# A change to a kernel

A Trainium2 kernel in raw Bass. Each change is traced through the code before it is run; then its result is given, and at the end why.

## The inputs

From the reference program:

~~~python
D_MODEL = 2048
BATCH = 1
SEQ = 512
DEPTH = 1
DEC_BATCH = 8
DEC_SEQ = 1
PAST_LEN = 4096
PAGE_SIZE = 128
A_HEADS = 8
A_WIDTH = D_MODEL // 2
A_HEAD_DIM = A_WIDTH // A_HEADS
SGU_CHUNK = 128
B_HEADS = 4
B_VAL_WIDTH = D_MODEL - A_WIDTH
B_VAL_DIM = B_VAL_WIDTH // B_HEADS
B_KEY_DIM = B_VAL_DIM // 2
B_KEY_WIDTH = B_HEADS * B_KEY_DIM
GATE_RANK = 16
GATE_TAU = 16.0
GLA_CHUNK = 64
MIX_WIDTH = A_WIDTH + B_VAL_WIDTH
IN_SIZES = (2 * A_WIDTH, B_KEY_WIDTH, B_KEY_WIDTH, B_VAL_WIDTH, B_VAL_WIDTH, GATE_RANK)
IN_COLS = 2 * A_WIDTH + 2 * B_KEY_WIDTH + 2 * B_VAL_WIDTH + GATE_RANK
IN_SPLITS = [2 * A_WIDTH, 2 * A_WIDTH + B_KEY_WIDTH, 2 * A_WIDTH + 2 * B_KEY_WIDTH,
             2 * A_WIDTH + 2 * B_KEY_WIDTH + B_VAL_WIDTH, 2 * A_WIDTH + 2 * B_KEY_WIDTH + 2 * B_VAL_WIDTH]
MEM_LEN = 256
X_HEADS = 4
X_HEAD_DIM = D_MODEL // X_HEADS
N_KEYS = 128
N_EXPERTS = N_KEYS * N_KEYS
PEER_HEADS = 8
PEER_QDIM = 256
PEER_HALF = PEER_QDIM // 2
PEER_TOPK = 16
def setup_inputs(seed: int = 0) -> dict:
    key = jax.random.key(seed)
    ks = jax.random.split(key, 32)
    def nrm(k, shape, scale):
        return jax.random.normal(k, shape, dtype=jnp.float32) * scale
    def gain(k, shape):
        return 1.0 + nrm(k, shape, 0.05)
    L = DEPTH
    return {
        "x_prompt": nrm(ks[0], (BATCH, SEQ, D_MODEL), 1.0),
        "x_sample": nrm(ks[1], (DEC_BATCH, DEC_SEQ, D_MODEL), 1.0),
        "mem_prompt": nrm(ks[2], (BATCH, MEM_LEN, D_MODEL), 1.0),
        "cache_mem_k": nrm(ks[3], (L, DEC_BATCH, MEM_LEN, X_HEADS, X_HEAD_DIM), 1.0),
        "cache_mem_v": nrm(ks[4], (L, DEC_BATCH, MEM_LEN, X_HEADS, X_HEAD_DIM), 1.0),
        "state_gla": nrm(ks[5], (L, DEC_BATCH, B_HEADS, B_KEY_DIM, B_VAL_DIM), 0.1),
        "g_mix": gain(ks[6], (L, D_MODEL)),
        "w_in": nrm(ks[7], (L, D_MODEL, IN_COLS), D_MODEL ** -0.5),
        "w_alpha": nrm(ks[8], (L, GATE_RANK, B_KEY_WIDTH), GATE_RANK ** -0.5),
        "b_alpha": nrm(ks[9], (L, B_KEY_WIDTH), 0.1),
        "w_s": nrm(ks[10], (L, A_HEADS, SGU_CHUNK, SGU_CHUNK), SGU_CHUNK ** -0.5),
        "b_s": gain(ks[11], (L, A_HEADS, SGU_CHUNK)),
        "g_sgu": gain(ks[12], (L, A_HEADS, A_HEAD_DIM)),
        "g_gla": gain(ks[13], (L, B_HEADS, B_VAL_DIM)),
        "w_out": nrm(ks[14], (L, MIX_WIDTH, D_MODEL), MIX_WIDTH ** -0.5),
        "g_mem": gain(ks[15], (L, D_MODEL)),
        "w_xk": nrm(ks[16], (L, D_MODEL, D_MODEL), D_MODEL ** -0.5),
        "w_xv": nrm(ks[17], (L, D_MODEL, D_MODEL), D_MODEL ** -0.5),
        "g_xq": gain(ks[18], (L, D_MODEL)),
        "w_xq": nrm(ks[19], (L, D_MODEL, D_MODEL), D_MODEL ** -0.5),
        "w_xo": nrm(ks[20], (L, D_MODEL, D_MODEL), D_MODEL ** -0.5),
        "g_ffn": gain(ks[21], (L, D_MODEL)),
        "w_pq": nrm(ks[22], (L, D_MODEL, PEER_HEADS * PEER_QDIM), D_MODEL ** -0.5),
        "sub_keys": nrm(ks[23], (L, PEER_HEADS, 2, N_KEYS, PEER_HALF), PEER_HALF ** -0.5),
        "u_emb": nrm(ks[24], (L, N_EXPERTS, D_MODEL), D_MODEL ** -0.5),
        "v_emb": nrm(ks[25], (L, N_EXPERTS, D_MODEL), 0.5),
        "g_final": gain(ks[26], (D_MODEL,)),
    }
def setup_inputs(seed=0):
    import zlib
    import numpy as np
    out = dict(_drawn_inputs(seed))
    spreads = {}
    factors = {}
    for name, (base, spread) in spreads.items():
        noise = np.random.default_rng([zlib.crc32(name.encode()), seed]).standard_normal(out[name].shape)
        drawn = base * np.exp(spread * noise) if base else spread * noise
        out[name] = __import__('jax').numpy.asarray(drawn.astype(out[name].dtype))
    for name, factor in factors.items():
        out[name] = (out[name] * factor).astype(out[name].dtype)
    return out
~~~

## The kernel

This version passes the check below. Parts that the changes do not touch are left out, as marked.

~~~python
from contextlib import ExitStack
import numpy as np
import concourse.bass as bass
from concourse import mybir
F32 = mybir.dt.float32
U32 = mybir.dt.uint32
ALU = mybir.AluOpType
ACT = mybir.ActivationFunctionType
AX = mybir.AxisListType.X
P = 128
EPS = 1e-6
TAU = 16.0
SUB = 32
REF = 15
NEG = -3.0e38
class Chain:
    def __init__(self, eng, sem):
        self.eng, self.sem, self.base, self.local = eng, sem, 0, 0
    def link(self, ins):
        ins.then_inc(self.sem, 1)
        self.local += 1
        self.eng.wait_ge(self.sem, self.base + self.local)
    def enter(self, i, per):
        state = (self.base, self.local, per)
        self.base, self.local = i * per + (self.base + self.local), 0
        return state
    def leave(self, state, count):
        assert self.local == state[2], (self.local, state[2])
        self.base, self.local = state[0], state[1] + count * state[2]
def program(nc, x_prompt, x_sample, mem_prompt, cache_mem_k, cache_mem_v, state_gla, g_mix, w_in, w_alpha,
# ... lines 31 to 33 left out
    D = x_prompt.shape[2]
    TP = x_prompt.shape[1]
    TS = x_sample.shape[0]
    T = TP + TS
    HALF = T // 2
    KD = D // P
    NT = TP // P
    M = mem_prompt.shape[1]
    AH = w_s.shape[1]
    BH = state_gla.shape[2]
    BV = state_gla.shape[4]
    NV = BV // P
# ... lines 46 to 48 left out
    PH = sub_keys.shape[1]
    TOPK = 16
    E = PH * TOPK
    RANK = w_alpha.shape[1]
    NSUB = P // SUB
    KF = sum(NT * SUB * (i + 1) for i in range(NSUB))
    assert NT == 4 and KD == 16 and TS == 8 and E == P and T % 2 == 0
    with ExitStack() as ctx:
        def sb(name, shape, dt=F32):
            return ctx.enter_context(nc.sbuf_tensor(name, shape, dt))
        def sem(name):
# ... lines 60 to 66 stand in the diff
        ra = sb("ra", [P, 8192])
        rowbuf = ra[:, :].rearrange("p (s d) -> p s d", s=4)
        varow = ra[:, 0:4096].rearrange("p (r c) -> p r c", r=NT)
        vrow = ra[:, 4096:8192].rearrange("p (r c) -> p r c", r=NT)
        kTm = ra[:, 0:4096].rearrange("p (k m) -> p k m", k=KD)
        vmr = ra[:, 4096:8192].rearrange("p (a d) -> p a d", a=2)
        srow = sb("srow", [TS, 2048 + 512])
        vas, vbs, kss = srow[:, 0:1024], srow[:, 1024:2048], srow[:, 2048:2560]
        rq = sb("rq", [P, 3 * BH * T])
        qT = rq[:, 0:BH * T].rearrange("p (h t) -> p h t", h=BH)
        kT = rq[:, BH * T:2 * BH * T].rearrange("p (h t) -> p h t", h=BH)
        G = rq[:, 2 * BH * T:3 * BH * T].rearrange("p (h t) -> p h t", h=BH)
        memT = mT[:, :, 0:M]
        wring = sb("wring", [P, 2, KD, P])
        stg = sb("stg", [P, 2, T])
        rstdB = sb("rstdB", [P, 2, HALF])
        sq = sb("sq", [P, 2, T])
        ident = sb("ident", [P, P])
# ... lines 85 to 87 left out
        bsB = sb("bsB", [P, AH, P])
        gsguB = sb("gsguB", [P, AH * P])
# ... lines 90 to 96 left out
        epsT = sb("epsT", [P, 1])
        ss = sb("ss", [P, 16])
        rs = sb("rs", [P, 16])
# ... lines 100 to 114 left out
        kf_i, at = [], 0
# ... lines 116 to 123 left out
        on = hflat[:, GS0 + BV:GS0 + BV + NT * BV].rearrange("p (r v) -> p r v", r=NT)
# ... lines 125 to 133 left out
        assert SN0 + 192 <= KD * T
        pT = [rq[:, 4096 + a * 1024:4096 + (a + 1) * 1024].rearrange("p (m t) -> p m t", m=2) for a in range(2)]
        kv_ring = [rq[:, a * D:(a + 1) * D] for a in range(2)]
        qmask = [stg[0:TS, 0, 0:512], stg[0:TS, 1, 0:512], sq[0:TS, 0, 0:512], sq[0:TS, 1, 0:512]]
        wsf = wsT[:, :, :].rearrange("p h c -> p (h c)")
        sS = wsf[:, 0:64].rearrange("p (m h b) -> p m h b", m=2, h=XH)
        ssc = wsf[:, 64:72].rearrange("p (m h) -> p m h", m=2)
        pS = wsf[0:XH * TS, 128:128 + M]
        pST = wsf[:, 384:448].rearrange("p (m c) -> p m c", m=2)
        xhf = xh[:, :, :, :].rearrange("p a k t -> p (a k t)")
# ... lines 144 to 162 stand in the diff
        sv, si, sif = work(32), work(32, U32), work(32)
        ts, pos, posi, posj = work(TOPK), work(TOPK, U32), work(TOPK, U32), work(TOPK, U32)
        pif, pjf, pa, pb = work(TOPK), work(TOPK), work(TOPK), work(TOPK)
        ex, jota, jint = work(TOPK), work(TOPK), work(TOPK, mybir.dt.int32)
# ... lines 167 to 173 stand in the diff
        kT_scr = nc.dram_tensor("kT_scratch", [KD, P, M], F32, kind="Internal").ap()
        x_scr = nc.dram_tensor("x_scratch", [T, D], F32, kind="Internal").ap()
        S = {}
        def s(name):
            if name not in S:
                S[name] = sem(name)
            return S[name]
        block = ctx.enter_context(nc.Block())
        xk0, xv0, in0, out0, xq0, xo0, pq0 = 0, 16, 32, 72, 88, 104, 120
        stages = [(w_xk, xk0, 16), (w_xv, xv0, 16), (w_in, in0, 40), (w_out, out0, 16), (w_xq, xq0, 16),
                  (w_xo, xo0, 16), (w_pq, pq0, 16)]
        def pe_product(eng, i, slot, b0, moving, width):
            eng.wait_ge(s(f"w_loaded{slot}"), i * 16 + (b0 // 2 + 1) * 16)
            eng.wait_ge(s("product_read"), i * 2 + (b0 + slot + 1))
            for k in range(KD):
                if width == T:
                    for a in range(2):
                        mm = eng.matmul(pg[slot][:, a, 0:HALF], wring[:, slot, k], moving[:, k, a * HALF:(a + 1) * HALF],
                                        start=(k == 0), stop=(k == KD - 1))
                else:
                    mm = eng.matmul(pg[slot][:, 0, 0:width], wring[:, slot, k], moving[:, k, 0:width],
                                    start=(k == 0), stop=(k == KD - 1))
            mm.then_inc(s("product_done"), 1)
        def await_product(eng, i, slot, b0):
            eng.wait_ge(s("product_done"), i * 2 + (b0 + slot + 1))
        item_rows = [P, P, P, P, P, P, TS]
        @block.sync
        def _(eng):
# ... lines 202 to 207 left out
            def load_weights(w, b0, count, first):
                wv = w[0, :, 0:count * P].rearrange("(k p) (n c) -> n p k c", p=P, c=P)
                start = 0
                if first:
                    start = 1
                    for slot in range(2):
                        eng.dma_start(wring[:, slot], wv[slot]).then_inc(s(f"w_loaded{slot}"), 16)
                    for item in range(4, 7):
                        load_rows(item)
                with eng.Fori(start, count // 2) as i:
                    for slot in range(2):
                        eng.wait_ge(s("product_done"), i * 2 + (b0 + slot - 1))
                        eng.dma_start(wring[:, slot], wv[i * 2 + slot]).then_inc(s(f"w_loaded{slot}"), 16)
            for a, g in enumerate((g_mix, g_mem, g_xq, g_ffn)):
                eng.dma_start(stg[a * KD:(a + 1) * KD, 0, 0:P], g[0].rearrange("(k p) -> k p", p=P)).then_inc(s("gains_loaded"), 16)
            eng.dma_start(stg[4 * KD:4 * KD + BH, 0, 0:P], b_alpha[0].rearrange("(k p) -> k p", p=P)).then_inc(s("gains_loaded"), 16)
            eng.dma_start(stg[4 * KD + BH:NG, 0, 0:P], g_gla[0].rearrange("h (v p) -> (h v) p", p=P)).then_inc(s("gains_loaded"), 16)
            for item in range(4):
                load_rows(item)
            first = True
            for n, (w, b0, count) in enumerate(stages):
# ... lines 229 to 243 stand in the diff
            def passed():
                eng.sem_inc(s("pool_passed"), 1)
            eng.dma_start(hflat[:, 0:AH * P].rearrange("p (h c) -> p h c", h=AH),
                          w_s[0].rearrange("h t s -> t h s")).then_inc(s("ws_loaded"), 16)
# ... lines 248 to 253 stand in the diff
            eng.affine_select(out=tri[:, :], in_=tri[:, :], compare_op=ALU.is_ge, fill=0.0, base=0,
                              pattern=[[1, P]], channel_multiplier=-1).then_inc(s("masks_ready"), 1)
            eng.affine_select(out=e8[:, :, :], in_=e8[:, :, :], compare_op=ALU.not_equal, fill=1.0, base=0,
                              pattern=[[1, TS], [-1, TS]], channel_multiplier=0).then_inc(s("masks_ready"), 1)
            eng.wait_ge(s("ws_loaded"), 16)
            wsrow = hflat[:, 0:AH * P].rearrange("p (h c) -> p h c", h=AH)
            eng.affine_select(out=wsrow, in_=wsrow, compare_op=ALU.is_ge, fill=0.0, base=0,
                              pattern=[[0, AH], [-1, P]], channel_multiplier=1).then_inc(s("ws_masked"), 1)
            eng.dma_start(bsB[:, :, :].rearrange("p h c -> p (h c)"),
                          b_s[0].rearrange("h c -> (h c)").partition_broadcast(P)).then_inc(s("consts_loaded"), 16)
            eng.dma_start(gsguB[:, :], g_sgu[0].rearrange("h c -> (h c)").partition_broadcast(P)).then_inc(s("consts_loaded"), 16)
# ... lines 265 to 270 left out
            for kv, dst in enumerate((mem_k_out, mem_v_out)):
                rows = dst[0, 0].rearrange("(a m) h d -> m a (h d)", a=2).rearrange("m a (n c) -> n m a c", c=P)
                with eng.Fori(0, KD // 2) as i:
                    for slot in range(2):
                        if kv == 0:
                            eng.wait_ge(s("product_read"), i * 2 + (xk0 + slot + 3))
                            passed()
                            eng.dma_start(kT_scr[i * 2 + slot], stg[:, slot, 0:M]).then_inc(s(f"kT_stored{slot}"), 16)
# ... lines 279 to 323 left out
            for n in range(4 * NT + 4):
# ... lines 325 to 327 left out
                eng.dma_start(x_scr[r * P:r * P + rows, c * 512:(c + 1) * 512],
                              xst[n % 2][0:rows]).then_inc(s(f"x_stored{n % 2}"), 16)
            for a in range(2):
                eng.wait_ge(s(f"x_stored{a}"), 16 * (2 * NT + 2))
            eng.dma_start(gffnB, g_ffn[0].partition_broadcast(P)).then_inc(s("peer_consts"), 16)
# ... lines 333 to 350 stand in the diff
                            eng.wait_ge(s("u_used"), r * E + g * 8 + (c0 + c + 1))
                            passed()
                            eng.indirect_dma_start(urow[c], None, u_emb[0], bass.IndirectOffsetOnAxis(ap=idx8[:, c0 + c:c0 + c + 1], axis=0)
                                                   ).then_inc(s(f"u_loaded{c}"), 16)
                            eng.wait_ge(s("v_used"), r * E + g * 8 + (c0 + c + 1))
# ... lines 356 to 362 stand in the diff
                eng.indirect_dma_start(urow[c], None, u_emb[0], bass.IndirectOffsetOnAxis(ap=idxS[:, t:t + 1], axis=0)
                                       ).then_inc(s(f"u_loaded{c}"), 16)
                eng.wait_ge(s("v_used"), NT * E + t + 1)
                eng.indirect_dma_start(vexp[c], None, v_emb[0], bass.IndirectOffsetOnAxis(ap=idxS[:, t:t + 1], axis=0)
                                       ).then_inc(s(f"v_loaded{c}"), 16)
# ... lines 368 to 371 left out
        def _(eng):
            def turn(out, src, n):
                return eng.transpose(out, src, ident[0:n, 0:n])
            def product_loop(b0, count, moving, width, after=None):
                with eng.Fori(0, count // 2) as i:
                    for slot in range(2):
                        pe_product(eng, i, slot, b0, moving, width)
                    if after:
                        after(i)
            def norm_sum(n):
                def add(i, a, start):
# ... lines 383 to 399 left out
            eng.sem_inc(s("v_used"), 4)
# ... lines 401 to 621 left out
            eng.wait_ge(s("product_read"), 2 + pq0)
            norm_sum(2)
            for n in range(4 * NT + 4):
# ... lines 625 to 627 left out
                for a in range(4):
                    k = 4 * c + a
                    src = xT[:, k, r * P:(r + 1) * P] if r < NT else xT[:, k, TP:T]
                    mm = turn(pt[2 + n % 2][0:(P if r < NT else TS), a * P:(a + 1) * P], src, P)
                mm.then_inc(s("xrow_turned"), 1)
            eng.wait_ge(s("xrow_staged"), 4 * NT + 4)
            for n in range(4):
                eng.wait_ge(s("keys_loaded"), 64)
                if n >= 2:
                    eng.wait_ge(s("keys_read"), n - 1)
                for a in range(4):
# ... lines 639 to 679 stand in the diff
            for t in range(TS):
                eng.wait_ge(s("hmask_ready"), t + 1)
                for c in range(4):
                    mm = eng.matmul(pt[c][:, :], ones[0:TS, :], ystage[0:TS, c * 512:(c + 1) * 512], start=True, stop=True)
                mm.then_inc(s("hB_done"), 1)
                c = t % 4
                eng.wait_ge(s("diag_ready"), NT * E + t + 1)
                eng.wait_ge(s(f"v_loaded{c}"), (NT * E // 4 + t // 4 + 1) * 16)
                for d in range(4):
                    mm = eng.matmul(acc(d)[0:TS], wmask[c], vexp[c][:, d * 512:(d + 1) * 512], start=False, stop=True,
                                    skip_group_check=True)
                mm.then_inc(s("v_used"), 1)
        @block.vector
        def _(eng):
            ch = Chain(eng, s("dve_chain"))
            for name, n in (("product_read", 2), ("head_out", 2), ("sstate_read", 1), ("cache_used0", 1),
                            ("cache_used1", 1), ("u_used", 4), ("y_ready", 1), ("head_selected", 1)):
                eng.sem_inc(s(name), n)
            eng.memset(ones[:, :], 1.0).then_inc(s("ones_ready"), 1)
            eng.memset(epsT[:, :], EPS).then_inc(s("ones_ready"), 1)
# ... lines 700 to 736 left out
                        eng.tensor_copy(stg[:, slot, 0:M], pg[slot][:, 0, 0:M]).then_inc(s("product_read"), 1)
# ... lines 738 to 744 left out
            def read_loop(b0, count, ins_of, before=None):
                with eng.Fori(0, count // 2) as i:
                    for slot in range(2):
                        await_product(eng, i, slot, b0)
                        if before:
                            before(i, slot)
                        ins_of(i * 2 + slot, slot).then_inc(s("product_read"), 1)
# ... lines 752 to 757 left out
            prod = [pg[a][:, :, 0:HALF] for a in range(2)]
# ... lines 759 to 874 left out
            with eng.Fori(0, TS // 2) as i:
                for a in range(2):
# ... lines 877 to 880 left out
                    for h in range(BH):
                        ins = eng.scalar_tensor_tensor(stin[a][:, h, :], stin[a][:, h, :], ea[:, h, bass.ds(i * 2 + a, 1)],
# ... lines 883 to 888 left out
            for h in range(BH):
                for v in range(NV):
                    m = mT[:, AH + h * NV + v, TP:T]
                    ins = eng.scalar_tensor_tensor(m, oS[:, h, v, :], col_gla[:, h * NV + v:h * NV + v + 1], m, ALU.mult, ALU.mult)
# ... lines 893 to 901 left out
            for u in range(XH * NT):
# ... lines 903 to 908 left out
                eng.tensor_scalar(stg[:, a, 0:M], stg[:, a, 0:M], rs[:, 4 + a:5 + a], None, ALU.mult).then_inc(s("p_ready"), 1)
            eng.wait_ge(s("qs_copied"), 1)
            eng.wait_ge(s("p_turned"), XH * NT)
            with eng.Fori(0, TS) as b:
                st = ch.enter(b, 0)
                eng.wait_ge(s("qB_done"), b + 1)
                for c in range(4):
                    ins = eng.tensor_scalar(qmask[c], srow[0:TS, c * 512:(c + 1) * 512], ident[0:TS, bass.ds(b, 1)], None,
                                            ALU.mult)
                ins.then_inc(s("qmask_ready"), 1)
                eng.wait_ge(s("qB_done"), b + 2)
                for a in range(2):
                    eng.wait_ge(s(f"cache_loaded{a}"), b * 16 + 16)
                    for h in range(XH):
                        keys = kv_ring[a][:, h * XD:(h + 1) * XD]
                        ins = eng.tensor_tensor_reduce(keys, keys, pt[h], 1.0, 0.0, ALU.mult, ALU.add, ssc[:, a, h:h + 1])
                    ins.then_inc(s(f"cache_used{a}"), 1)
# ... lines 926 to 928 left out
            ch.leave(st, TS)
            NS = XH * TS
            eng.wait_ge(s("ss_turned"), 1)
            ch.link(eng.tensor_reduce(ss[0:NS, 4:5], pt[0][0:NS, 0:M], AX, ALU.max))
            eng.tensor_scalar(ss[0:NS, 6:7], ss[0:NS, 4:5], -1.0, None, ALU.mult).then_inc(s("p_max"), 1)
            eng.wait_ge(s("pS_exp"), 1)
            ch.link(eng.reciprocal(rs[0:NS, 4:5], ss[0:NS, 8:9]))
            eng.tensor_scalar(pS, pS, rs[0:NS, 4:5], None, ALU.mult).then_inc(s("pS_ready"), 1)
# ... lines 937 to 1043 stand in the diff
                eng.tensor_tensor_reduce(urow[c], urow[c], pt4[:, :, :].rearrange("p a d -> p (a d)"), 1.0, 0.0, ALU.mult,
                                         ALU.add, act4[:, c:c + 1]).then_inc(s("u_used"), 1)
            eng.wait_ge(s("y_squared"), NT + 1)
            ch.link(eng.tensor_tensor(ss[0:TS, 3:4], ss[0:TS, 1:2], ss[0:TS, 2:3], ALU.add))
            eng.sem_inc(s("y_summed"), 1)
            finish(TS, NT)
        @block.scalar
        def _(eng):
            ch = Chain(eng, s("act_chain"))
            act = eng.activation
            for name, n in (("memrow_ready", 2), ("val_read", 2), ("os_read", 1), ("oxs_read", 1), ("sc_copied", 1), ("act_read", 4)):
                eng.sem_inc(s(name), n)
            eng.wait_ge(s("ones_ready"), 3)
            for item in range(2):
                eng.wait_ge(s(f"rows_loaded{item}"), 16)
                ch.link(act(hflat[:, 2048:4096], rowbuf[:, item, :], ACT.Square, accum_out=ss[:, item:item + 1]))
                act(ss[:, item:item + 1], ss[:, item:item + 1], ACT.Sqrt, bias=epsT[:, :], scale=1.0 / D).then_inc(s("mem_root"), 1)
            for b0 in (xk0, xv0):
                with eng.Fori(0, KD // 2) as i:
                    for slot in range(2):
                        eng.wait_ge(s("mem_turned"), i * 2 + (b0 + slot + 3))
                        eng.wait_ge(s(f"memrow_stored{slot}"), i * 16 + (b0 // 2 + 1) * 16)
                        eng.copy(rq[:, slot * M:(slot + 1) * M], pt[slot][:, 0:M]).then_inc(s("memrow_ready"), 1)
            def norm_squares(n):
                with eng.Fori(0, KD // 2) as i:
                    for a in range(2):
                        eng.wait_ge(s("sq_used"), i * 2 + (n * KD + a + 1))
                        act(sq[:, a, :], xT[:, i * 2 + a, :], ACT.Square).then_inc(s("sq_ready"), 1)
# ... lines 1072 to 1079 left out
            def value_rows(i, a, first, rows, srows):
                eng.wait_ge(s("val_turned"), i * 2 + (first + a + 3))
                at = bass.ds((i * 2 + a) * P, P)
# ... lines 1083 to 1106 left out
            with eng.Fori(0, BH) as j:
# ... lines 1108 to 1115 left out
                for r in range(NT):
                    ins = act(on[:, r, :], pt[2 + r // 2][:, (r % 2) * BV:(r % 2 + 1) * BV], ACT.Square,
                              accum_out=ss[:, r:r + 1])
# ... lines 1119 to 1148 left out
            def out_rows(h):
                for k in range(XK):
                    n = h * XK + k
                    eng.wait_ge(s("xo_done"), n + 1)
                    eng.copy(hT[:, n, 0:TP], pg[(n % 4) // 2][:, n % 2, :]).then_inc(s("xo_read"), 1)
# ... lines 1154 to 1162 left out
            eng.copy(srow[0:TS, 0:D].rearrange("p (a d) -> p a d", a=4), pt4[0:TS]).then_inc(s("qs_copied"), 1)
            NS = XH * TS
            eng.wait_ge(s("p_max"), XH * NT + 1)
            act(pS, pt[0][0:NS, 0:M], ACT.Exp, bias=ss[0:NS, 6:7], accum_out=ss[0:NS, 8:9]).then_inc(s("pS_exp"), 1)
            eng.wait_ge(s("pS_turned"), 1)
            eng.copy(pST, pt[1][:, 0:2 * NS].rearrange("p (m c) -> p m c", m=2)).then_inc(s("pST_ready"), 1)
            with eng.Fori(0, TS) as b:
                eng.wait_ge(s("oxs_done"), b + 2)
                eng.copy(hT[:, :, bass.ds(b + TP, 1)], pt[2][:, 0:KD].unsqueeze(2)).then_inc(s("oxs_read"), 1)
            eng.wait_ge(s("product_read"), 2 + pq0)
            norm_squares(2)
            for n in range(4 * NT + 4):
                rows = P if n // 4 < NT else TS
                eng.wait_ge(s("xrow_turned"), n + 1)
                if n >= 2:
                    eng.wait_ge(s(f"x_stored{n % 2}"), 16 * (n // 2))
                eng.copy(xst[n % 2][0:rows], pt[2 + n % 2][0:rows]).then_inc(s("xrow_staged"), 1)
# ... lines 1180 to 1227 stand in the diff
                act(g4[:, c:c + 1], act4[:, c:c + 1], ACT.Gelu_apprx_tanh).then_inc(s("act_read"), 1)
                eng.wait_ge(s("act_read"), NT * E + t + 5)
# ... lines 1230 to 1236 stand in the diff
_OUTS = [(1, 512, 2048), (8, 1, 2048), (1, 1, 256, 4, 512), (1, 1, 256, 4, 512), (1, 1, 4, 128, 256),
         (1, 8, 4, 128, 256), (1, 1, 128, 8, 128), (1, 8, 1, 8, 128)]
def kernel(**inputs):
    import concourse.bacc as _bacc
    from concourse.bass_utils import run_bass_kernel_spmd as _run
    nc = _bacc.Bacc("TRN2", target_bir_lowering=False, num_devices=1)
    arrays, args = {}, []
    for name in _INS:
        a = np.ascontiguousarray(inputs[name])
        arrays[f"in_{name}_dram"] = a
        args.append(nc.dram_tensor(f"in_{name}_dram", a.shape, mybir.dt.from_np(a.dtype), kind="ExternalInput").ap())
    for i, shape in enumerate(_OUTS):
# ... lines 1249 to 1252 left out
~~~

## The check

Each version is built for the chip and then run in the instruction-level simulator with its race detector on. The run must end, and the outputs must be finite and agree with the reference within bounds. A version can fail by a data race, a semaphore race, a deadlock, NaN or inf, wrong values, a read of memory that it has not written, or a refusal by the build. The simulator fills memory that was never written with NaN and refuses most reads of bytes that still belong to an earlier tile. The race detector takes semaphore waits and drains, with what follows from them, as order. Queue order serves between TensorE's matmuls and transposes, except in the row-tile case below; on another engine it does not order a compute instruction's write after an earlier compute instruction's read, whatever the distance. It also counts as data races, when nothing orders them, two engines on one PSUM bank and 32-partition quadrant, reads included; two matmuls from different row tiles of one tiling mode into one bank and quadrant; and two Pool instructions in which different Q7 cores both read or both write the same 16 partitions, the cores being counted from each operand's start partition. A wait on an engine's compute instruction covers its earlier compute instructions. Most reads of SBUF or PSUM bytes last written under another tensor's name are refused, padding included.

## Change 1, to the kernel above

~~~diff
--- before.py
+++ after.py
@@ -60,7 +60,8 @@
             return ctx.enter_context(nc.semaphore(name))
         xh = sb("xh", [P, 2, KD, T])
         xT, hT = xh[:, 0], xh[:, 1]
-        mT = sb("mT", [P, KD, T])
+        mflat = sb("mT", [P, KD * T + (NT + 1) * P - T])
+        mT = mflat[:, 0:KD * T].rearrange("p (k t) -> p k t", k=KD)
         m2 = mT[:, :, :].rearrange("p k (a t) -> p k a t", a=2)
         x2 = xh[:, 0].rearrange("p k (a t) -> p k a t", a=2)
         hflat = xh[:, 1].rearrange("p k t -> p (k t)")
@@ -144,19 +145,22 @@
         urow = [xhf[:, c * D:(c + 1) * D] for c in range(4)]
         vexp = [xhf[:, (4 + c) * D:(5 + c) * D] for c in range(4)]
         skT = ra[:, 0:D].rearrange("p (n c) -> p n c", n=2 * PH)
-        xrow, ystage, hrow = (ra[:, a * D:(a + 1) * D] for a in (1, 2, 3))
+        xrow, ystage = ra[:, D:2 * D], ra[:, 2 * D:3 * D]
+        hrow = [ra[:, 3 * D:4 * D], rq[:, 2 * D:3 * D]]
         skr = ra[:, 3 * D:4 * D].rearrange("p (n c) -> p n c", n=2 * PH)
         xst = [ra[:, D + a * 512:D + (a + 1) * 512] for a in range(2)]
         gffnB, gfinB = rq[:, 0:D], rq[:, D:2 * D]
-        wf = wring[:, :, :, :].rearrange("p a k c -> p (a k c)")
-        at = [0]
+        pools = [[gsguB[:, :], AH * P], [bsB[:, :, :].rearrange("p h c -> p (h c)"), AH * P], [wsf, AH * P],
+                 [stg[:, :, :].rearrange("p a t -> p (a t)"), 2 * T]]
         def work(n, dt=F32):
-            ap = wf[:, at[0]:at[0] + n]
-            at[0] += n
+            pool = next(p for p in pools if p[1] >= n)
+            pool[1] -= n
+            ap = pool[0][:, pool[1]:pool[1] + n]
             return ap if dt == F32 else ap.bitcast(dt)
         diag = [work(P) for _ in range(4)]
-        idx_all, idx8, idxS = work(E, U32), work(8, U32), work(TS, U32)
-        gate_all, idxf_all, gateS = work(E), work(E), work(TS)
+        idx_all, gate_all = [work(E, U32) for _ in range(2)], [work(E) for _ in range(2)]
+        idx8, idxS = work(8, U32), work(TS, U32)
+        idxf, gateS = work(E), work(TS)
         sc, sc2, cand, cand2 = work(2 * P), work(2 * P), work(2 * P), work(2 * P)
         onehot = work(2 * P)
         qs = work(2 * P)
@@ -167,7 +171,6 @@
         act4, g4, w4 = work(4), work(4), work(4)
         ntop, esum, erec = work(1), work(1), work(1)
         wmask = [work(TS) for _ in range(4)]
-        assert at[0] <= 2 * KD * P
         pg = [ctx.enter_context(nc.psum_tensor(f"pg{i}", [P, 2, 512], F32)) for i in range(2)]
         pt4 = ctx.enter_context(nc.psum_tensor("pt4", [P, 4, 512], F32))
         pt = [pt4[:, i] for i in range(4)]
@@ -229,15 +232,19 @@
                 load_weights(w, b0, count, first)
                 first = False
             eng.sem_inc(s("y_stored"), 16)
+            def load_xrow(r):
+                n = P if r < NT else TS
+                eng.dma_start(xrow[0:n], x_scr[r * P:r * P + n, :]).then_inc(s("xrow_loaded"), 16)
+            for a in range(2):
+                eng.wait_ge(s(f"x_stored{a}"), 16 * (2 * NT + 2))
+            load_xrow(0)
             for r in range(NT + 1):
-                n = P if r < NT else TS
-                for a in range(2):
-                    eng.wait_ge(s(f"x_stored{a}"), 16 * (2 * NT + 2))
-                eng.wait_ge(s("y_ready"), r + 1)
-                eng.dma_start(xrow[0:n], x_scr[r * P:r * P + n, :]).then_inc(s("xrow_loaded"), 16)
+                if r < NT:
+                    eng.wait_ge(s("acc_started"), 4 * (r + 1))
+                    load_xrow(r + 1)
                 eng.wait_ge(s("y_ready"), r + 2)
                 dst = y_prompt[0, r * P:(r + 1) * P, :] if r < NT else y_sample[:, 0, :]
-                eng.dma_start(dst, ystage[0:n]).then_inc(s("y_stored"), 16)
+                eng.dma_start(dst, ystage[0:(P if r < NT else TS)]).then_inc(s("y_stored"), 16)
             eng.wait_ge(s("y_stored"), 16 * (NT + 2))
         @block.gpsimd
         def _(eng):
@@ -248,6 +255,7 @@
             eng.memset(ident[:, :], 0.0).then_inc(s("pool_set"), 1)
             eng.memset(tri[:, :], 1.0).then_inc(s("pool_set"), 1)
             eng.memset(e8[:, :, :], 0.0).then_inc(s("pool_set"), 1)
+            eng.memset(mflat[:, KD * T:], 0.0)
             eng.wait_ge(s("pool_set"), 3)
             eng.affine_select(out=ident[:, :], in_=ident[:, :], compare_op=ALU.not_equal, fill=1.0, base=0,
                               pattern=[[-1, P]], channel_multiplier=1).then_inc(s("masks_ready"), 1)
@@ -333,18 +341,17 @@
             eng.dma_start(gfinB, g_final.partition_broadcast(P)).then_inc(s("peer_consts"), 16)
             for h in range(0, 16, 4):
                 eng.dma_start(skr[:, h:h + 4, :], sub_keys[0].rearrange("h c n d -> n (h c) d")[:, h:h + 4, :]).then_inc(s("keys_loaded"), 16)
-            eng.wait_ge(s("product_read"), 2 + pq0 + 16)
             eng.iota(jint, pattern=[[1, TOPK]], base=0, channel_multiplier=0
                      ).then_inc(s("iota_made"), 1)
-            with eng.Fori(0, NT) as r:
-                eng.wait_ge(s("picks_ready"), r + 1)
+            def gather_tile(r, p):
+                eng.wait_ge(s("head_selected"), r * PH + (PH + 1))
                 passed()
                 with eng.Fori(0, E // 8) as g:
                     for half in range(2):
                         c0 = half * 4
                         eng.wait_ge(s("u_used"), r * E + g * 8 + (c0 + 1))
                         eng.wait_ge(s("v_used"), r * E + g * 8 + (c0 + 1))
-                        eng.tensor_copy(idx8[:, c0:c0 + 4], idx_all[:, bass.ds(g * 8 + c0, 4)]).then_inc(s("idx_copied"), 1)
+                        eng.tensor_copy(idx8[:, c0:c0 + 4], idx_all[p][:, bass.ds(g * 8 + c0, 4)]).then_inc(s("idx_copied"), 1)
                         for c in range(4):
                             if c == 0:
                                 eng.wait_ge(s("idx_copied"), r * (E // 4) + g * 2 + (half + 1))
@@ -356,7 +363,11 @@
                             passed()
                             eng.indirect_dma_start(vexp[c], None, v_emb[0], bass.IndirectOffsetOnAxis(ap=idx8[:, c0 + c:c0 + c + 1], axis=0)
                                                    ).then_inc(s(f"v_loaded{c}"), 16)
-            eng.wait_ge(s("picks_ready"), NT + 1)
+            eng.wait_ge(s("product_read"), 2 + pq0 + 16)
+            with eng.Fori(0, NT // 2) as i:
+                for p in range(2):
+                    gather_tile(i * 2 + p, p)
+            eng.wait_ge(s("picks_ready"), 1)
             for t in range(TS):
                 c = t % 4
                 eng.wait_ge(s("u_used"), NT * E + t + 1)
@@ -639,41 +650,49 @@
                     mm = turn(pt[2 + n % 2][:, a * P:(a + 1) * P], skr[:, 4 * n + a, :], P)
                 mm.then_inc(s("keys_turned"), 1)
             eng.wait_ge(s("ht_ready"), 3 * KD)
-            product_loop(pq0, 16, hT, T)
+            eng.wait_ge(s("keys_read"), 4)
+            def key_scores(r, h):
+                eng.wait_ge(s("qs_ready"), r * PH + h + 1)
+                eng.wait_ge(s("sc_copied"), r * PH + h + 1)
+                for c in range(2):
+                    mm = eng.matmul(pt[0][:, c * P:(c + 1) * P], qs[:, c * P:(c + 1) * P], skT[:, h * 2 + c, :],
+                                    start=True, stop=True)
+                mm.then_inc(s("sc_done"), 1)
+            for slot in range(2):
+                pe_product(eng, 0, slot, pq0, hT, T)
+            with eng.Fori(0, PH - 1) as h:
+                pe_product(eng, h + 1, 0, pq0, hT, T)
+                key_scores(0, h)
+                pe_product(eng, h + 1, 1, pq0, hT, T)
+            key_scores(0, PH - 1)
             eng.wait_ge(s("product_read"), 2 + pq0 + 16)
-            eng.wait_ge(s("keys_read"), 4)
             def acc(c):
                 return pg[c // 2][:, c % 2, :]
-            def select(n, r):
-                with eng.Fori(0, PH) as h:
-                    eng.wait_ge(s("qs_ready"), r * PH + h + 1)
-                    eng.wait_ge(s("sc_copied"), r * PH + h + 1)
-                    for c in range(2):
-                        mm = eng.matmul(pt[0][0:n, c * P:(c + 1) * P], qs[:, c * P:c * P + n], skT[:, h * 2 + c, :],
-                                        start=True, stop=True)
-                    mm.then_inc(s("sc_done"), 1)
-            with eng.Fori(0, NT) as r:
-                select(P, r)
+            def tile_sum(r):
                 eng.wait_ge(s("xrow_loaded"), r * 16 + 16)
                 eng.wait_ge(s("y_ready"), r + 1)
                 for c in range(4):
                     eng.matmul(acc(c), ident[:, :], xrow[:, c * 512:(c + 1) * 512], start=True, stop=True
                                ).then_inc(s("acc_started"), 1)
-                with eng.Fori(0, E // 4) as g:
-                    for c in range(4):
-                        eng.wait_ge(s("diag_ready"), r * E + g * 4 + (c + 1))
-                        eng.wait_ge(s(f"v_loaded{c}"), (r * (E // 4) + g) * 16 + 16)
-                        for d in range(4):
-                            mm = eng.matmul(acc(d), diag[c], vexp[c][:, d * 512:(d + 1) * 512], start=False, stop=True,
-                                            skip_group_check=True)
-                        mm.then_inc(s("v_used"), 1)
-            select(TS, NT)
+                with eng.Fori(0, PH) as h:
+                    key_scores(r + 1, h)
+                    with eng.Fori(0, TOPK // 4) as g:
+                        for c in range(4):
+                            eng.wait_ge(s("diag_ready"), r * E + h * TOPK + g * 4 + (c + 1))
+                            eng.wait_ge(s(f"v_loaded{c}"), (r * (E // 4) + h * (TOPK // 4) + g) * 16 + 16)
+                            for d in range(4):
+                                mm = eng.matmul(acc(d), diag[c], vexp[c][:, d * 512:(d + 1) * 512], start=False, stop=True,
+                                                skip_group_check=True)
+                            mm.then_inc(s("v_used"), 1)
+            with eng.Fori(0, NT // 2) as i:
+                for p in range(2):
+                    tile_sum(i * 2 + p)
             eng.wait_ge(s("picks_made"), 1)
-            turn(pt[1][:, 0:TS], idxf_all[0:TS, :], TS)
-            turn(pt[1][:, TS:2 * TS], gate_all[0:TS, :], TS).then_inc(s("picks_turned"), 1)
+            turn(pt[1][:, 0:TS], idxf[0:TS, :], TS)
+            turn(pt[1][:, TS:2 * TS], gate_all[0][0:TS, :], TS).then_inc(s("picks_turned"), 1)
             eng.wait_ge(s("xrow_loaded"), (NT + 1) * 16)
             eng.wait_ge(s("y_ready"), NT + 1)
-            eng.wait_ge(s("picks_ready"), NT + 1)
+            eng.wait_ge(s("picks_ready"), 1)
             for c in range(4):
                 eng.matmul(acc(c)[0:TS], ident[0:TS, 0:TS], xrow[0:TS, c * 512:(c + 1) * 512], start=True, stop=True
                            ).then_inc(s("acc_started"), 1)
@@ -937,107 +956,109 @@
             read_loop(xo0, 16, lambda n, a: eng.tensor_tensor(x2[:, n], x2[:, n], prod[a], ALU.add))
             eng.wait_ge(s("product_read"), 2 + pq0)
             norm_operand(2, col_ffn)
-            read_loop(pq0, 16, lambda n, a: eng.tensor_tensor(m2[:, n], prod[a], rstdB[:, :, :], ALU.mult))
             eng.wait_ge(s("iota_made"), 1)
-            eng.wait_ge(s("product_read"), 2 + pq0 + 16)
             ch.link(eng.tensor_copy(jota, jint))
-            eng.wait_ge(s("peer_consts"), 32)
             def passed():
                 eng.sem_inc(s("dve_passed"), 1)
-            def top16(n, vals, idx, table, rest):
+            def top16(vals, idx, table, rest):
                 passed()
-                ch.link(eng.max(vals[0:n, 0:8], table[0:n]))
+                ch.link(eng.max(vals[:, 0:8], table))
                 passed()
-                eng.max_index(idx[0:n, 0:8], vals[0:n, 0:8], table[0:n])
-                ch.link(eng.match_replace(rest[0:n], vals[0:n, 0:8], table[0:n], NEG))
+                eng.max_index(idx[:, 0:8], vals[:, 0:8], table)
+                ch.link(eng.match_replace(rest, vals[:, 0:8], table, NEG))
                 passed()
-                ch.link(eng.max(vals[0:n, 8:16], rest[0:n]))
+                ch.link(eng.max(vals[:, 8:16], rest))
                 passed()
-                ch.link(eng.max_index(idx[0:n, 8:16], vals[0:n, 8:16], rest[0:n]))
-            def select_head(n, r, h):
+                ch.link(eng.max_index(idx[:, 8:16], vals[:, 8:16], rest))
+            def select_head(r, h, p):
                 eng.wait_ge(s("sc_copied"), r * PH + h + 2)
                 for c in range(2):
-                    top16(n, sv[:, c * 16:c * 16 + 16], si[:, c * 16:c * 16 + 16], sc[:, c * P:(c + 1) * P], sc2[:, c * P:(c + 1) * P])
-                shape = [n, TOPK, TOPK]
-                c3, o3 = (x[0:n].rearrange("p (i j) -> p i j", i=TOPK) for x in (cand, onehot))
-                eng.tensor_copy(sif[0:n], si[0:n])
+                    top16(sv[:, c * 16:c * 16 + 16], si[:, c * 16:c * 16 + 16], sc[:, c * P:(c + 1) * P], sc2[:, c * P:(c + 1) * P])
+                shape = [P, TOPK, TOPK]
+                c3, o3 = (x.rearrange("p (i j) -> p i j", i=TOPK) for x in (cand, onehot))
+                eng.tensor_copy(sif, si)
                 ch.link(eng.tensor_tensor(c3, sv[0:n, 0:16].unsqueeze(2).broadcast_to(shape),
                                           sv[0:n, 16:32].unsqueeze(1).broadcast_to(shape), ALU.add))
-                top16(n, ts, pos, cand, cand2)
-                eng.tensor_scalar(ntop[0:n], ts[0:n, 0:1], -1.0, None, ALU.mult).then_inc(s("top_ready"), 1)
-                eng.tensor_scalar(posi[0:n], pos[0:n], 4, None, ALU.logical_shift_right)
-                ch.link(eng.tensor_scalar(posj[0:n], pos[0:n], 15, None, ALU.bitwise_and))
-                eng.tensor_copy(pif[0:n], posi[0:n])
-                ch.link(eng.tensor_copy(pjf[0:n], posj[0:n]))
+                top16(ts, pos, cand, cand2)
+                eng.tensor_scalar(ntop, ts[0:n, 0:1], -1.0, None, ALU.mult).then_inc(s("top_ready"), 1)
+                eng.tensor_scalar(posi, pos, 4, None, ALU.logical_shift_right)
+                ch.link(eng.tensor_scalar(posj, pos, 15, None, ALU.bitwise_and))
+                eng.tensor_copy(pif, posi)
+                ch.link(eng.tensor_copy(pjf, posj))
                 for c, (pf, out) in enumerate(((pif, pa), (pjf, pb))):
-                    ch.link(eng.tensor_tensor(o3, jota[0:n].unsqueeze(1).broadcast_to(shape),
-                                              pf[0:n].unsqueeze(2).broadcast_to(shape), ALU.is_equal))
+                    ch.link(eng.tensor_tensor(o3, jota.unsqueeze(1).broadcast_to(shape),
+                                              pf.unsqueeze(2).broadcast_to(shape), ALU.is_equal))
                     ch.link(eng.tensor_tensor(o3, o3, sif[0:n, c * 16:c * 16 + 16].unsqueeze(1).broadcast_to(shape), ALU.mult))
-                    ch.link(eng.tensor_reduce(out[0:n], o3, AX, ALU.add))
+                    ch.link(eng.tensor_reduce(out, o3, AX, ALU.add))
                 at = bass.ds(h * TOPK, TOPK)
-                ch.link(eng.scalar_tensor_tensor(pa[0:n], pa[0:n], float(P), pb[0:n], ALU.mult, ALU.add))
-                if n == P:
-                    eng.tensor_copy(idx_all[:, at], pa)
-                else:
-                    eng.tensor_copy(idxf_all[0:n, at], pa[0:n])
+                ch.link(eng.scalar_tensor_tensor(pa, pa, float(P), pb, ALU.mult, ALU.add))
+                eng.tensor_copy(idx_all[p][:, at], pa)
                 eng.wait_ge(s("top_exp"), r * PH + h + 1)
-                ch.link(eng.reciprocal(erec[0:n], esum[0:n]))
-                eng.tensor_scalar(gate_all[0:n, at], ex[0:n], erec[0:n], None, ALU.mult).then_inc(s("head_selected"), 1)
-            def norm_rows(n, r):
+                ch.link(eng.reciprocal(erec, esum))
+                eng.tensor_scalar(gate_all[p][:, at], ex, erec, None, ALU.mult).then_inc(s("head_selected"), 1)
+            def norm_rows(r, p):
                 eng.wait_ge(s("xrow_root"), r + 1)
-                ch.link(eng.reciprocal(rs[0:n, 0:1], ss[0:n, 0:1]))
-                eng.scalar_tensor_tensor(hrow[0:n], xrow[0:n], rs[0:n, 0:1], gffnB[0:n], ALU.mult, ALU.mult
-                                         ).then_inc(s("hrow_ready"), 1)
+                ch.link(eng.reciprocal(rs[:, 0:1], ss[:, 0:1]))
+                eng.scalar_tensor_tensor(hrow[p], xrow, rs[:, 0:1], gffnB, ALU.mult, ALU.mult).then_inc(s("hrow_ready"), 1)
                 eng.wait_ge(s("hrow_ready"), r + 1)
                 passed()
             def finish(n, r):
                 eng.wait_ge(s("y_root"), r + 1)
-                ch.link(eng.reciprocal(rs[0:n, 0:1], ss[0:n, 3:4]))
+                ch.link(eng.reciprocal(rs[0:n, 1:2], ss[0:n, 3:4]))
                 eng.wait_ge(s("y_stored"), r * 16 + 16)
                 for a in range(2):
                     ins = eng.scalar_tensor_tensor(ystage[0:n, a * 1024:(a + 1) * 1024].rearrange("p (c d) -> p c d", c=2),
-                                                   pg[a][0:n], rs[0:n, 0:1],
+                                                   pg[a][0:n], rs[0:n, 1:2],
                                                    gfinB[0:n, a * 1024:(a + 1) * 1024].rearrange("p (c d) -> p c d", c=2),
                                                    ALU.mult, ALU.mult)
                 ins.then_inc(s("y_ready"), 1)
             SEL = 23
-            with eng.Fori(0, NT) as r:
-                sr = ch.enter(r, SEL * PH + 4)
+            def query_block(i, slot):
+                await_product(eng, i, slot, pq0)
+                eng.tensor_tensor(m2[:, i * 2 + slot], prod[slot], rstdB[:, :, :], ALU.mult).then_inc(s("product_read"), 1)
+            for slot in range(2):
+                query_block(0, slot)
+            with eng.Fori(0, PH - 1) as h:
+                sh = ch.enter(h, SEL)
+                query_block(h + 1, 0)
+                select_head(0, h, 0)
+                query_block(h + 1, 1)
+            ch.leave(sh, PH - 1)
+            select_head(0, PH - 1, 0)
+            eng.wait_ge(s("peer_consts"), 32)
+            norm_rows(0, 0)
+            def tile(r, p):
                 with eng.Fori(0, PH) as h:
                     sh = ch.enter(h, SEL)
-                    select_head(P, r, h)
+                    select_head(r + 1, h, 1 - p)
+                    with eng.Fori(0, TOPK // 4) as g:
+                        for c in range(4):
+                            eng.wait_ge(s(f"u_loaded{c}"), (r * (E // 4) + h * (TOPK // 4) + g) * 16 + 16)
+                            eng.wait_ge(s("act_read"), r * E + h * TOPK + g * 4 + (c + 1))
+                            eng.tensor_tensor_reduce(urow[c], urow[c], hrow[p], 1.0, 0.0, ALU.mult, ALU.add, act4[:, c:c + 1]
+                                                     ).then_inc(s("u_used"), 1)
                 ch.leave(sh, PH)
-                eng.wait_ge(s("head_selected"), r * PH + PH + 1)
-                eng.sem_inc(s("picks_ready"), 1)
-                norm_rows(P, r)
-                with eng.Fori(0, E // 4) as g:
-                    for c in range(4):
-                        eng.wait_ge(s(f"u_loaded{c}"), (r * (E // 4) + g) * 16 + 16)
-                        eng.wait_ge(s("act_read"), r * E + g * 4 + (c + 1))
-                        eng.tensor_tensor_reduce(urow[c], urow[c], hrow, 1.0, 0.0, ALU.mult, ALU.add, act4[:, c:c + 1]
-                                                 ).then_inc(s("u_used"), 1)
+                norm_rows(r + 1, 1 - p)
                 eng.wait_ge(s("y_squared"), r + 1)
                 ch.link(eng.tensor_tensor(ss[:, 3:4], ss[:, 1:2], ss[:, 2:3], ALU.add))
-                ch.link(eng.tensor_scalar(ss[:, 3:4], ss[:, 3:4], 1.0, None, ALU.mult))
                 eng.sem_inc(s("y_summed"), 1)
                 finish(P, r)
-            ch.leave(sr, NT)
-            with eng.Fori(0, PH) as h:
-                sh = ch.enter(h, SEL)
-                select_head(TS, NT, h)
-            ch.leave(sh, PH)
-            eng.wait_ge(s("head_selected"), NT * PH + PH + 1)
+            with eng.Fori(0, NT // 2) as i:
+                sr = ch.enter(i, 2 * (SEL * PH + 3))
+                for p in range(2):
+                    tile(i * 2 + p, p)
+            ch.leave(sr, NT // 2)
+            ch.link(eng.tensor_copy(idxf, idx_all[0]))
             eng.sem_inc(s("picks_made"), 1)
             eng.wait_ge(s("picks_turned"), 1)
             eng.tensor_copy(idxS, pt[1][:, 0:TS])
             eng.tensor_copy(gateS, pt[1][:, TS:2 * TS]).then_inc(s("picks_ready"), 1)
-            norm_rows(TS, NT)
             eng.wait_ge(s("y_stored"), 16 * (NT + 1))
             for t in range(TS):
                 c = t % 4
                 if t >= 1:
                     eng.wait_ge(s("hB_done"), t)
-                eng.tensor_scalar(ystage[0:TS], hrow[0:TS], ident[0:TS, t:t + 1], None, ALU.mult).then_inc(s("hmask_ready"), 1)
+                eng.tensor_scalar(ystage[0:TS], hrow[0][0:TS], ident[0:TS, t:t + 1], None, ALU.mult).then_inc(s("hmask_ready"), 1)
                 eng.wait_ge(s("hB_done"), t + 1)
                 eng.wait_ge(s(f"u_loaded{c}"), (NT * E // 4 + t // 4 + 1) * 16)
                 eng.wait_ge(s("act_read"), NT * E + t + 1)
@@ -1180,48 +1201,57 @@
             for n in range(4):
                 eng.wait_ge(s("keys_turned"), n + 1)
                 eng.copy(skT[:, 4 * n:4 * n + 4, :], pt[2 + n % 2].rearrange("p (n c) -> p n c", n=4)).then_inc(s("keys_read"), 1)
-            eng.wait_ge(s("product_read"), 2 + pq0 + 16)
-            def select_head(n, r, h, cols):
-                eng.copy(qs.rearrange("p (c t) -> p c t", c=2)[:, :, 0:n], cols).then_inc(s("qs_ready"), 1)
+            def select_head(r, h):
+                for c in range(2):
+                    ins = eng.copy(qs[:, c * P:(c + 1) * P], mflat[:, bass.ds(r * P + h * (2 * T) + c * T, P)])
+                ins.then_inc(s("qs_ready"), 1)
                 eng.wait_ge(s("sc_done"), r * PH + h + 1)
                 eng.wait_ge(s("head_selected"), r * PH + h + 1)
-                eng.copy(sc[0:n], pt[0][0:n, 0:2 * P]).then_inc(s("sc_copied"), 1)
+                eng.copy(sc, pt[0][:, 0:2 * P]).then_inc(s("sc_copied"), 1)
                 eng.wait_ge(s("top_ready"), r * PH + h + 1)
-                act(ex[0:n], ts[0:n], ACT.Exp, bias=ntop[0:n], accum_out=esum[0:n]).then_inc(s("top_exp"), 1)
-            def row_root(n, r):
+                act(ex, ts, ACT.Exp, bias=ntop, accum_out=esum).then_inc(s("top_exp"), 1)
+            def row_root(r, p):
                 eng.wait_ge(s("xrow_loaded"), r * 16 + 16)
-                ch.link(act(hrow[0:n], xrow[0:n], ACT.Square, accum_out=ss[0:n, 0:1]))
-                act(ss[0:n, 0:1], ss[0:n, 0:1], ACT.Sqrt, bias=epsT[0:n], scale=1.0 / D).then_inc(s("xrow_root"), 1)
-            def y_root(n, r):
+                ch.link(act(hrow[p], xrow, ACT.Square, accum_out=ss[:, 0:1]))
+                act(ss[:, 0:1], ss[:, 0:1], ACT.Sqrt, bias=epsT[:, :], scale=1.0 / D).then_inc(s("xrow_root"), 1)
+            def y_root(n, r, p):
                 eng.wait_ge(s("v_used"), r * E + (E + 4) if n == P else NT * E + TS + 4)
                 for a in range(2):
-                    ins = act(hrow[0:n, a * 1024:(a + 1) * 1024].rearrange("p (c d) -> p c d", c=2), pg[a][0:n], ACT.Square,
+                    ins = act(hrow[p][0:n, a * 1024:(a + 1) * 1024].rearrange("p (c d) -> p c d", c=2), pg[a][0:n], ACT.Square,
                               accum_out=ss[0:n, 1 + a:2 + a])
                 ins.then_inc(s("y_squared"), 1)
                 eng.wait_ge(s("y_summed"), r + 1)
                 act(ss[0:n, 3:4], ss[0:n, 3:4], ACT.Sqrt, bias=epsT[0:n], scale=1.0 / D).then_inc(s("y_root"), 1)
-            with eng.Fori(0, NT) as r:
-                sr = ch.enter(r, 1 + 2 * E)
+            with eng.Fori(0, PH) as h:
+                eng.wait_ge(s("product_read"), h * 2 + (pq0 + 4))
+                select_head(0, h)
+            row_root(0, 0)
+            def tile(r, p):
                 with eng.Fori(0, PH) as h:
-                    select_head(P, r, h, mT[:, bass.ds(h * 2, 2), bass.ds(r * P, P)])
-                row_root(P, r)
-                with eng.Fori(0, E // 4) as g:
-                    sg = ch.enter(g, 8)
-                    for c in range(4):
-                        eng.wait_ge(s("u_used"), r * E + g * 4 + (c + 5))
-                        act(g4[:, c:c + 1], act4[:, c:c + 1], ACT.Gelu_apprx_tanh).then_inc(s("act_read"), 1)
-                        eng.wait_ge(s("act_read"), r * E + g * 4 + (c + 5))
-                        ch.link(act(w4[:, c:c + 1], gate_all[:, bass.ds(g * 4 + c, 1)], ACT.Copy, scale=g4[:, c:c + 1]))
-                        eng.wait_ge(s("v_used"), r * E + g * 4 + (c + 1))
-                        ch.link(act(diag[c], ident[:, :], ACT.Copy, scale=w4[:, c:c + 1]))
-                        eng.sem_inc(s("diag_ready"), 1)
-                ch.leave(sg, E // 4)
-                y_root(P, r)
-            ch.leave(sr, NT)
-            with eng.Fori(0, PH) as h:
-                select_head(TS, NT, h, mT[:, bass.ds(h * 2, 2), TP:T])
-            row_root(TS, NT)
-            eng.wait_ge(s("picks_ready"), NT + 1)
+                    sh = ch.enter(h, 2 * TOPK)
+                    select_head(r + 1, h)
+                    with eng.Fori(0, TOPK // 4) as g:
+                        sg = ch.enter(g, 8)
+                        for c in range(4):
+                            n = r * E + h * TOPK + g * 4
+                            eng.wait_ge(s("u_used"), n + (c + 5))
+                            act(g4[:, c:c + 1], act4[:, c:c + 1], ACT.Gelu_apprx_tanh).then_inc(s("act_read"), 1)
+                            eng.wait_ge(s("act_read"), n + (c + 5))
+                            ch.link(act(w4[:, c:c + 1], gate_all[p][:, bass.ds(h * TOPK + g * 4 + c, 1)], ACT.Copy,
+                                        scale=g4[:, c:c + 1]))
+                            eng.wait_ge(s("v_used"), n + (c + 1))
+                            ch.link(act(diag[c], ident[:, :], ACT.Copy, scale=w4[:, c:c + 1]))
+                            eng.sem_inc(s("diag_ready"), 1)
+                    ch.leave(sg, TOPK // 4)
+                ch.leave(sh, PH)
+                row_root(r + 1, 1 - p)
+                y_root(P, r, p)
+            with eng.Fori(0, NT // 2) as i:
+                sr = ch.enter(i, 2 * (1 + 2 * E))
+                for p in range(2):
+                    tile(i * 2 + p, p)
+            ch.leave(sr, NT // 2)
+            eng.wait_ge(s("picks_ready"), 1)
             for t in range(TS):
                 c = t % 4
                 eng.wait_ge(s("u_used"), NT * E + t + 5)
@@ -1230,7 +1260,7 @@
                 ch.link(act(w4[:, c:c + 1], gateS[:, t:t + 1], ACT.Copy, scale=g4[:, c:c + 1]))
                 eng.wait_ge(s("v_used"), NT * E + t + 1)
                 act(wmask[c], e8[:, t, :], ACT.Copy, scale=w4[:, c:c + 1]).then_inc(s("diag_ready"), 1)
-            y_root(TS, NT)
+            y_root(TS, NT, 0)
 _INS = ["x_prompt", "x_sample", "mem_prompt", "cache_mem_k", "cache_mem_v", "state_gla", "g_mix", "w_in", "w_alpha",
         "b_alpha", "w_s", "b_s", "g_sgu", "g_gla", "w_out", "g_mem", "w_xk", "w_xv", "g_xq", "w_xq", "w_xo", "g_ffn",
         "w_pq", "sub_keys", "u_emb", "v_emb", "g_final"]
~~~

### Trace

1. The hunks in the diff's order.
- mT becomes a view of `mflat`, [P, KD*T + 120], with T = 520.
- `hrow` becomes two buffers, ra[3D:4D] and rq[2D:3D]. `work` draws from gsguB, bsB, wsf and stg. idx_all and gate_all are doubled, and idxf replaces idxf_all.
- Sync: `load_xrow(r+1)` waits on acc_started instead of y_ready.
- Pool: a memset of the mflat tail, iota moved earlier, and `gather_tile` gated by head_selected.
- PE: key_scores is interleaved with the query products and with the expert sums.
- DVE: helpers lose the parameter `n`, and selection of tile r+1 is interleaved with tile r.
- ACT: the same interleave, with qs read from mflat windows.

2. The work space. diag 512 + idx_all 256 + gate_all 256 = 1024 words fill gsguB. In bsB go idx8 8, idxS 8, idxf 128, gateS 8 and sc, sc2, cand 768, which makes 920 and leaves 104. sv, si, sif take 96 of those. cand2, onehot and qs take 768 of wsf, leaving 256. The eleven 16-word tiles take 176 more. The small tiles that are printed fit in the remainder. Each request finds a pool, so `next` does not run out on the printed requests. mflat grows by 120 words per partition, which is small.

3. Does the early iota overwrite live data? The eleven 16-word tiles descend from wsf column 256, so jint is at 80:96. sS uses 0:64, ssc 64:72, pS 128:384 and pST 384:448. The iota also follows the Pool waits `x_stored >= 16 * (2 * NT + 2)`, after attention. It meets none of those views.

4. The mflat windows. A window starts at r*128 + h*1040 + c*520. At r=0, h=0 these are 0 and 520. At r=2, h=3 they are 3376 and 3896. At r=4, h=7, c=1 the start is 512+7280+520 = 8312 and the end is 8440. mflat has 8320+120 = 8440 columns, so the last window ends exactly at the tensor's end. The tail is written by `eng.memset(mflat[:, KD * T:], 0.0)`, under the same name.

5. The selection counts. head_selected starts at 1. `gather_tile(0)` waits for 9, which is all eight heads of tile 0. A middle tile, r=2, waits for 25, and r=3 waits for 33. Each matches the printed DVE increments. PE scores h=0..6 in the product loop and 7 after it, while ACT waits for product_read h*2+124. The initial 2 plus 120 earlier products plus 2 makes 124, so head 0's two blocks exist before qs is copied.

6. The DVE operands. The new signature is `def select_head(r, h, p)`, and the new `top16` has no `n` either. The body still contains `sv[0:n, 0:16].unsqueeze(2).broadcast_to(shape)`, `sv[0:n, 16:32]`, `sif[0:n, c * 16:c * 16 + 16]` and `eng.tensor_scalar(ntop, ts[0:n, 0:1], ...)`. Which n is it? It is no argument any more, so Python takes it from the enclosing function. The printed binding at that level is `for name, n in (("product_read", 2), ... ("head_selected", 1))`, which ends with n = 1. The lambda and helper parameters named n are local to their own functions. A later rebinding could only be in lines left out, and the verdict rests on the printed one.

7. With n = 1, the call `select_head(0, 0, 0)`, traced once as the body of the first Fori, has these shapes. c3 is [128,16,16]. sv[0:1, 0:16] has one partition and is asked to broadcast to 128. Is that a legal operand? A stretched partition dimension would need step 0. The Trainium skill's SBUF page says that a compute operand's partitions come from dim 0, which must step exactly one row, and that the compiler back end refuses anything else. If `broadcast_to` itself objects, the build stops there. Further on, ntop is [128,1] while `ts[0:1, 0:1]` is [1,1], a partition mismatch with no broadcast at all. No line widens it. The same text is used for every tile, so no trip avoids it.

8. The new xrow reload. Sync executes `eng.wait_ge(s("acc_started"), 4 * (r + 1))` and then `load_xrow(r + 1)`. At r=0, PE needs xrow_loaded 16 and y_ready 1, which is pre-incremented, before the four identity matmuls. Must DVE's `norm_rows(0, 0)` or ACT's `row_root(0, 0)` have read xrow by then? PE's last prior handshakes are key_scores(0, 7), which waits for qs_ready and sc_copied of 8, and the wait after it for product_read of 138. None of these implies hrow_ready 1. The DMA of tile 1 into xrow is therefore unordered with the tile 0 reads by ACT and DVE, which is a race. For r=1, y_ready 2 follows finish(0), and in DVE order that follows norm_rows(1), which waits for xrow_root and hrow_ready. The later trips close.

9. The chain counts. Per head the links are: top16 three times at 4 = 12, candidate add 1, posj 1, pjf 1, two rounds of 3 = 6, pa 1, reciprocal 1. The sum is 23 = SEL. Per tile there are also the norm reciprocal, the y sum and the finish reciprocal, 3 in all. That matches `SEL * PH + 3`. On ACT, 2*TOPK per head plus one row_root link gives 2*128+1 per tile, as coded. The assertions in `leave` hold.

10. The weighing. Step 8 would be a data race in a run, but it is met only by a kernel that builds. Step 6 concerns operands formed while the program is being built, with one partition against 128, on every schedule. The forecast is that the build refuses the leftover `0:n` operands first. The remaining doubt is whether an omitted line rebinds n to 128, and in that case the xrow race would decide.

Verdict before the run: the build refuses it (chance of passing: 5 in 100).

### Result

The version failed with a data race.

~~~text
RaceCondition: Single-core race (core 0)
READ(ra) without proper synchronization with prior op WRITE(ra) that updates xrow_loaded to 32, but this READ only waited on xrow_loaded >= 16. The prior op is SDMA packets on HWDGE queue of SP (qSPDynamicHW) engines 0,1,2,3,4,5,6,7,8,9,10,11,12,13,14,15 (#150 on engine 0).
Prior Instruction I-262 :  SP DMACopy wait:S[acc_started]>=4 out=[dt.float32@ra_set+2048:[[8192, 128], [1, 2048]]] in=[dt.float32@x_scratch_set+262144:[[2048, 128], [1, 2048]]] queue=qSPDynamicHW mode=Copy oob_is_err=True cce_op=AluOpType.bypass single_packet=False ant_dge_precooked=True  update:S[xrow_loaded]+=16
Current Instruction I-5798 : ACT Activation wait:S[xrow_loaded]>=16 out=[dt.float32@ra_set+6144:[[8192, 128], [1, 2048]], dt.float32@ss_set:[[16, 128], [1, 1]]] in=[dt.float32@ra_set+2048:[[8192, 128], [1, 2048]], 0, 1, 0] func=ActivationFunctionType.Square  update:S[act_chain]++1
~~~

## Trying a fix

Step 8: I-262 refills xrow, raising xrow_loaded to 32 after acc_started>=4; ACT's I-5798 reads it after xrow_loaded>=16. Sync needs hrow_ready, which follows both readers; acc_started stays for PE. Step 6's leftover n slices, possibly one partition, are mended too.

~~~diff
--- before.py
+++ after.py
@@ -242,4 +242,5 @@
                 if r < NT:
                     eng.wait_ge(s("acc_started"), 4 * (r + 1))
+                    eng.wait_ge(s("hrow_ready"), r + 1)
                     load_xrow(r + 1)
                 eng.wait_ge(s("y_ready"), r + 2)
@@ -978,8 +979,8 @@
                 c3, o3 = (x.rearrange("p (i j) -> p i j", i=TOPK) for x in (cand, onehot))
                 eng.tensor_copy(sif, si)
-                ch.link(eng.tensor_tensor(c3, sv[0:n, 0:16].unsqueeze(2).broadcast_to(shape),
-                                          sv[0:n, 16:32].unsqueeze(1).broadcast_to(shape), ALU.add))
+                ch.link(eng.tensor_tensor(c3, sv[:, 0:16].unsqueeze(2).broadcast_to(shape),
+                                          sv[:, 16:32].unsqueeze(1).broadcast_to(shape), ALU.add))
                 top16(ts, pos, cand, cand2)
-                eng.tensor_scalar(ntop, ts[0:n, 0:1], -1.0, None, ALU.mult).then_inc(s("top_ready"), 1)
+                eng.tensor_scalar(ntop, ts[:, 0:1], -1.0, None, ALU.mult).then_inc(s("top_ready"), 1)
                 eng.tensor_scalar(posi, pos, 4, None, ALU.logical_shift_right)
                 ch.link(eng.tensor_scalar(posj, pos, 15, None, ALU.bitwise_and))
@@ -989,5 +990,5 @@
                     ch.link(eng.tensor_tensor(o3, jota.unsqueeze(1).broadcast_to(shape),
                                               pf.unsqueeze(2).broadcast_to(shape), ALU.is_equal))
-                    ch.link(eng.tensor_tensor(o3, o3, sif[0:n, c * 16:c * 16 + 16].unsqueeze(1).broadcast_to(shape), ALU.mult))
+                    ch.link(eng.tensor_tensor(o3, o3, sif[:, c * 16:c * 16 + 16].unsqueeze(1).broadcast_to(shape), ALU.mult))
                     ch.link(eng.tensor_reduce(out, o3, AX, ALU.add))
                 at = bass.ds(h * TOPK, TOPK)
~~~

hrow_ready r+1 comes from the DVE read of xrow, after xrow_root r+1 from ACT, so both readers precede the refill. No cycle arises: norm_rows(r) needs no load into xrow after that of tile r. The next increment needs the guarded load. Full slices match the 128-partition outputs whatever n was bound to. The remaining risk is a hidden race in the reused work space or in a left-out line. Chance of passing: 83 in 100.

The patched version passed the check.

The run confirms that the reported race is gone; the patched version was not run on a chip. The `hrow_ready` wait cures it and gives up only the refill's overlap with tile 0's reads. Later trips already had that order through `y_ready`. Waiting before `load_xrow(1)` alone would also do. The four `n` slices guess at a binding in left-out lines; they are not proven needed.

## Why change 1 failed

The check states the deciding rule: semaphore waits, not timing, give order between engines. The old code loaded tile r after `y_ready` r+1, so every reload came after DVE's `finish(r-1)`, and thus after that tile's `norm_rows`. The Trainium skill's architecture page says that engines run independently and that unsynchronised access is a real hazard. A chip could normalise tile 0 with tile 1's rows (not run).

The trace in hindsight. Step 8 found the reported race, with the right trip and the right readers. Step 10 ranked it below the refusal of steps 6 and 7, and that ranking failed.

Step 6 took n = 1 in `sv[0:n, 0:16]` and `ts[0:n, 0:1]` from the `for name, n in (...)` loop, and step 7 doubted the operands on every trip. The first run built the program with that text in it and simulated it, so no refusal followed from it. The patched version takes full slices there, so its pass does not show what the old ones would have computed. The value n has at that call is not printed. The loop is the last printed binding, but gaps lie between it and the call, so n = 1 was assumed and not derived. It should not have outranked a race whose waits are all printed.

A recount supports step 8's closure of later trips: `acc_started` 8 needs `y_ready` 2, which comes after `norm_rows(1, 1)`. The window end 8440 and the chain count 23 also hold.

To carry over. When a buffer's reload is moved earlier, list every engine that reads the old contents and check that the new wait follows each read. Trace the first trip separately, because a pre-incremented semaphore may give no order there.
